# A change to a kernel

A Trainium2 kernel in raw Bass. Each change is traced through the code before it is run; then its result is given, and at the end why.

## The inputs

From the reference program:

~~~python
D_MODEL = 1024
BATCH = 1
SEQ = 256
DEPTH = 2
N_MEM = 256
MLA_HEADS = 4
MLA_Q_RANK = 256
MLA_KV_RANK = 128
MLA_NOPE_DIM = 64
MLA_ROPE_DIM = 32
MLA_V_DIM = 64
FOX_HEADS = 6
FOX_HEAD_DIM = 64
FOX_GATE_BIAS_MEAN = 3.0
DIL_HEADS = 6
DIL_HEAD_DIM = 64
DILATED_PAIRS = ((128, 1), (512, 4), (2048, 16))
D_MIX = MLA_HEADS * MLA_V_DIM + FOX_HEADS * FOX_HEAD_DIM + DIL_HEADS * DIL_HEAD_DIM
IN_SPLITS = (MLA_Q_RANK, MLA_KV_RANK, MLA_ROPE_DIM,
             3 * FOX_HEADS * FOX_HEAD_DIM, FOX_HEADS,
             3 * DIL_HEADS * DIL_HEAD_DIM)
IN_COLS = sum(IN_SPLITS)
XATTN_HEADS = 4
N_EXPERTS = 16
N_GROUPS = 4
EXPERTS_PER_GROUP = N_EXPERTS // N_GROUPS
TOP_K = 2
D_EXPERT = 256
ROPE_THETA = 10000.0
Q_BLOCK = 128
DIL_BLOCK = 64
NORM_EPS = 1e-5
NEG_INF = -1e30
DEEPNORM_ALPHA = (2 * DEPTH) ** 0.25
DEEPNORM_BETA = (8 * DEPTH) ** -0.25
kernel_name = "hybrid_mla_fox_dilated_moe_deepnorm"
~~~

The reference program's inputs, by name, type and shape:

~~~text
x: float32 [1, 256, 1024]
mem: float32 [1, 256, 1024]
positions: int32 [1, 256]
w_in: float32 [2, 1024, 2726]
b_forget: float32 [2, 6]
mla_q_gain: float32 [2, 256]
mla_kv_gain: float32 [2, 128]
mla_w_uq: float32 [2, 256, 384]
mla_w_ukv: float32 [2, 128, 512]
w_mix_out: float32 [2, 1024, 1024]
ln_mix_g: float32 [2, 1024]
ln_mix_b: float32 [2, 1024]
xattn_w_q: float32 [2, 1024, 1024]
xattn_w_kv: float32 [2, 1024, 2048]
xattn_w_o: float32 [2, 1024, 1024]
ln_mem_g: float32 [2, 1024]
ln_mem_b: float32 [2, 1024]
router_w: float32 [1024, 16]
router_bias: float32 [16]
expert_w_gate: float32 [2, 16, 1024, 256]
expert_w_up: float32 [2, 16, 1024, 256]
expert_w_down: float32 [2, 16, 256, 1024]
ln_ffn_g: float32 [2, 1024]
ln_ffn_b: float32 [2, 1024]
~~~

## The kernel

This version passes the check below. Parts that the changes do not touch are left out, as marked.

~~~python
from contextlib import ExitStack
import numpy as np
import concourse.bass as bass
from concourse import mybir
F32 = mybir.dt.float32
F32R = mybir.dt.float32r
I32 = mybir.dt.int32
ALU = mybir.AluOpType
ACT = mybir.ActivationFunctionType
AX = mybir.AxisListType.X
P = 128
MLA_H, FOX_H, DIL_H, X_H = 4, 6, 6, 4
# ... lines 13 to 16 left out
NE, NG, EPG, DE = 16, 4, 4, 256
# ... lines 18 to 21 left out
RAW = 12
SPL = 4
TURNED, VALUED = 3, 4
class Signal:
    def __init__(self, sem, per, ahead=0):
        self.sem, self.per, self.ahead = sem, per, ahead
    def at(self, layer, count):
        return layer * self.per + (self.ahead + count)
def weight_stream(n_layers):
    subs = []
    for l in range(n_layers):
        if l:
# ... lines 34 to 43 stand in the diff
            subs += [(l, f"D{e}", j) for j in range(2)]
    return subs
def build(nc, x, mem, positions, w_in, b_forget, mla_q_gain, mla_kv_gain, mla_w_uq, mla_w_ukv, w_mix_out,
          ln_mix_g, ln_mix_b, xattn_w_q, xattn_w_kv, xattn_w_o, ln_mem_g, ln_mem_b, router_w, router_bias,
          expert_w_gate, expert_w_up, expert_w_down, ln_ffn_g, ln_ffn_b, out):
    _, T, DM = x.shape
    L = w_in.shape[0]
    TT = T // P
    KC = DM // P
# ... lines 53 to 64 left out
    stream = weight_stream(L)
    index = {key: i for i, key in enumerate(stream)}
# ... lines 67 to 74 left out
    landed_value, slot_total = [], [0] * RAW
    for i in range(len(stream)):
        slot_total[i % RAW] += brings(i)
        landed_value.append(slot_total[i % RAW])
    def between(l, first, end):
        return range(index[l, *first], index[l, *end])
    def hi_at(i):
        return i + 1
    def lo_at(i):
# ... lines 84 to 89 stand in the diff
        def sb(name, shape, dt=F32, at=None):
            size = int(np.prod(shape[1:])) * 4
            size = -(-size // 64) * 64
            if at is None:
                at = place[0]
                place[0] += size
            return nc.alloc_sbuf_tensor_at(name, shape, dt, offset=at), at + size
        raw, _ = sb("raw", [P, RAW, 1024])
        w_split, _ = sb("w_split", [P, 2, SPL, 1024], F32R)
        w_hi, w_lo = w_split[:, 0, :, :], w_split[:, 1, :, :]
        xs, _ = sb("xs", [P, TT, DM])
        xT_at = place[0]
        xT_hi, _ = sb("xT_hi", [P, KC, T], F32R)
        xT_lo, _ = sb("xT_lo", [P, KC, T], F32R)
        memT_hi, _ = sb("memT_hi", [P, KC, T], F32R)
        memT_lo, _ = sb("memT_lo", [P, KC, T], F32R)
        gb, _ = sb("gb", [P, 2, DM])
        ident, _ = sb("ident", [P, P])
        causal, _ = sb("causal", [P, 2 * P])
        dilmask, _ = sb("dilmask", [P, 2 * P])
        dilcount, _ = sb("dilcount", [P, 2 * P])
        upto, _ = sb("upto", [P, P], F32R)
        ones, _ = sb("ones", [P, P], F32R)
        cosb, _ = sb("cosb", [P, TT, 32])
        sinb, _ = sb("sinb", [P, TT, 32])
        gains, _ = sb("gains", [P, QR + KVR])
        bforget, _ = sb("bforget", [P, FOX_H])
        rbias, _ = sb("rbias", [P, NE])
        mhalf, _ = sb("mhalf", [P, 4])
        nmean, _ = sb("nmean", [P, 1])
        eps, _ = sb("eps", [P, 1])
        st, _ = sb("st", [P, 8, 4])
        mx, _ = sb("mx", [P, HEADS + X_H, TT])
        nmx, _ = sb("nmx", [P, HEADS + X_H, TT])
        sm, _ = sb("sm", [P, HEADS + X_H, TT])
        sm1, _ = sb("sm1", [P, HEADS, TT])
        ri, _ = sb("ri", [P, HEADS + X_H, TT])
        gates, _ = sb("gates", [P, TT, NE])
        earlier, _ = sb("earlier", [P, EPG, EPG])
        desc4, _ = sb("desc4", [P, TT * NG])
        iota, _ = sb("iota", [P, P])
        ing_r, _ = sb("ing", [P, TT * NG], F32R)
        ing = ing_r[:, :].bitcast(F32)
        g4, _ = sb("g4", [P, TT, EPG])
        posg, _ = sb("posg", [P, TT, NG])
        pos1, _ = sb("pos1", [P, TT])
        gs, _ = sb("gs", [P, NE])
        fl, _ = sb("fl", [P, 2 * NG + 2])
        flag, _ = sb("flag", [1, 2], I32)
        work = place[0]
        mixT_hi, _ = sb("mixT_hi", [P, KC, T], F32R)
        mixT_lo, _ = sb("mixT_lo", [P, KC, T], F32R)
        mq, _ = sb("mq", [P, TT, MLA_H, MLA_D])
        q_work = place[0]
        mk, _ = sb("mk", [P, TT, MLA_H, MLA_D])
        mv, _ = sb("mv", [P, TT, MLA_H, HD])
        fq, _ = sb("fq", [P, TT, FOX_H, FOX_D])
        fk, _ = sb("fk", [P, TT, FOX_H, FOX_D])
        fv, _ = sb("fv", [P, TT, FOX_H, HD])
        dq, _ = sb("dq", [P, TT, DIL_H, HD])
        dk, _ = sb("dk", [P, TT, DIL_H, HD])
        dv, _ = sb("dv", [P, TT, DIL_H, HD])
        kv_work = place[0]
        kTx, _ = sb("kTx", [P, KC, T])
        vx, _ = sb("vx", [P, TT, DM])
        head_work = place[0]
        qkT, _ = sb("qkT", [P, 2, 4 * P])
        probs, _ = sb("probs", [P, 16 * P])
        used = place[0]
        junk, _ = sb("junk", [P, DM], at=head_work)
        lat, _ = sb("lat", [P, TT, QR + KVR], at=head_work)
# ... lines 161 to 165 left out
        assert e6 <= used
        kf, _ = sb("kf", [P, TT, ROPE])
        fz, _ = sb("fz", [P, 4, TT * FOX_H])
        qTx, e4 = sb("qTx", [P, KC, T], at=q_work)
        xg_hi, m0 = sb("xg_hi", [P, KC, NG, P], F32R, at=work)
        xg_lo, m2 = sb("xg_lo", [P, KC, NG, P], F32R, at=m0)
        y_hi, m3 = sb("y_hi", [P, NG, DM], F32R, at=m2)
# ... lines 173 to 178 stand in the diff
        scaled_end, n2 = sb("scaled_end", [P, TT, DM], at=n1)
        assert n2 <= m2
        xs_hi, x1 = sb("xs_hi", [P, TT, DM], F32R, at=m3)
        xs_lo, x2 = sb("xs_lo", [P, TT, DM], F32R, at=x1)
        assert x2 <= m4
        xT_end = xT_at + 4 * 2 * KC * T
        selT, m1a = sb("selT", [P, NG, T], F32R, at=xT_at)
# ... lines 186 to 199 left out
        mem_tok, _ = sb("mem_tok", [P, TT, DM], at=work)
# ... lines 201 to 210 left out
        assert b6 <= used and b3 <= head_work and place[0] <= nc.sbuf_usable_end, (place[0], nc.sbuf_usable_end)
        bank = [ctx.enter_context(nc.psum_tensor(f"bank{i}", [P, 512], F32)) for i in range(8)]
        B_QK, B_S, B_PT, B_O = bank[4], bank[5], bank[6], bank[7]
        def sem(name):
            return ctx.enter_context(nc.semaphore(name))
        def signal(name, per, ahead=0):
# ... lines 217 to 235 stand in the diff
        last_of = {}
        for l_, name, j in stream:
            last_of[name] = max(j, last_of.get(name, 0))
        def job_done(l, name):
            if name in turning:
                return turned.sem, turned.at(l, turning.index(name) + 1)
# ... lines 242 to 247 stand in the diff
        split_free = sem("split_free")
        turned = signal("turned", 7)
        job_a = signal("job_a", evac_a[0][-1])
# ... lines 251 to 310 left out
        ov_in = [sem(f"ov_in{l}") for l in range(L)]
# ... lines 312 to 335 left out
        mem_done = sem("mem_done")
        mem_a = sem("mem_a")
# ... lines 338 to 344 stand in the diff
            assert sum(slots[l]) == len(fill)
            k = 0
            turns.append([])
            for n in slots[l]:
                turns[l].append(fill[k:k + n])
                k += n
            assert len(turns[l]) == HEADS + VALUED
            ahead_of.append(turns[l][1:] + [[index[l, "WO1", 0], index[l, "WO0", 3]]])
# ... lines 353 to 376 left out
        def _(sp):
# ... lines 378 to 380 left out
            def load(i):
                sp.wait_ge(lo_ready, lo_at(i - RAW))
                for dst, src in pieces_of(i):
                    sp.dma_start(dst, src).then_inc(raw_in[i % RAW], 16)
            def pieces_of(i):
                l, name, j = stream[i]
                slot = i % RAW
                row = raw[:, slot, 0:width(i)]
# ... lines 389 to 392 left out
                if name[1:].isdigit() and name[0] == "D":
                    return [(raw[:, slot, :], expert_w_down[l][int(name[1:])][j * P:(j + 1) * P, :])]
                if name in cols:
                    c0, n = cols[name]
                    return [(row.rearrange("p (k n) -> p k n", k=2), feat(w_in[l])[:, 2 * j:2 * j + 2, c0:c0 + n])]
                if name == "UQ":
                    return [(row.rearrange("p (k n) -> p k n", k=2), feat(mla_w_uq[l]))]
                if name == "UKV":
# ... lines 401 to 406 stand in the diff
                           "XO1": (xattn_w_o, 512)}[name]
                return [(row.rearrange("p (k n) -> p k n", k=2), feat(src[l])[:, 2 * j:2 * j + 2, c0:c0 + 512])]
            for i in range(len(stream)):
# ... lines 410 to 416 left out
            sp.wait_ge(x_ready.sem, x_ready.at(L - 1, 5))
            sp.dma_start(out[0][0:P, :], xs[:, 0, :]).then_inc(out_sent, 16)
            sp.wait_ge(end_half.sem, end_half.at(L - 1, 1))
            sp.dma_start(out[0][P:2 * P, 0:DM // 2], xs[:, 1, 0:DM // 2]).then_inc(out_sent, 16)
# ... lines 421 to 436 stand in the diff
            return engine.value_load(flag[0:1, 0:1], min_val=0, max_val=1)
        @block.gpsimd
        def _(pool):
# ... lines 440 to 443 left out
            inv = (np.float32(THETA) ** (-np.arange(32, dtype=np.float32) / np.float32(32))).astype(np.float32)
# ... lines 445 to 498 left out
            def rotate(l, dst, src, n_heads, half, step, n0):
# ... lines 500 to 512 left out
                nc.gpsimd.tensor_tensor(dst[:, :, :, 0:half], t[0], t[1], ALU.subtract).then_inc(rope_step.sem, 1)
                nc.gpsimd.tensor_tensor(dst[:, :, :, half:2 * half], t[2], t[3], ALU.add).then_inc(rope_step.sem, 1)
            def norm(l, n, g_dram, b_dram):
                pool.wait_ge(x_ready.sem, x_ready.at(l, 2 * n))
                pool.nop().then_inc(paused_p, 1)
# ... lines 518 to 520 left out
            def deviation(l):
                for t in range(TT):
                    k = t
                    pool.wait_ge(ln_sq.sem, ln_sq.at(l, k + 1))
                    pool.nop().then_inc(paused_p, 1)
# ... lines 526 to 531 left out
            for l in range(L):
# ... lines 533 to 537 left out
                pool.wait_ge(job_a.sem, job_a.at(l, evac_a[l][job["A"]]))
                pool.nop().then_inc(paused_p, 1)
# ... lines 540 to 548 left out
                pool.wait_ge(job_a.sem, job_a.at(l, evac_a[l][job["UQ"]]))
# ... lines 550 to 556 left out
                for n, (name, q) in enumerate((("DQ", dq), ("DK", dk))):
                    pool.wait_ge(job_a.sem, job_a.at(l, evac_a[l][job[name]]))
# ... lines 559 to 564 left out
                with pool.If(over > 0):
                    pool.wait_ge(split_free, free_at(index[l, f"D{NE - 1}", 1]))
                    pool.nop().then_inc(paused_p, 1)
                    with pool.Fori(0, EPG) as e:
                        pool.wait_ge(ov_used.sem, ov_used.at(l, e))
                        pool.nop().then_inc(paused_p, 1)
# ... lines 571 to 573 left out
                        pool.dma_start(ov_down[:, :, :], feat(expert_w_down[l].rearrange("(g e) k n -> g e k n", g=NG)[which][e])).then_inc(ov_in[l], 16)
        @block.scalar
        def _(act):
# ... lines 577 to 580 left out
            def turn_memory():
                for n in range(4):
                    act.wait_ge(mem_done, n + 1)
                    t, h = n // 2, n % 2
                    nc.scalar.activation(memT_hi[:, 4 * h:4 * h + 4, t * P:(t + 1) * P],
                                         bank[4 + n][:, :].rearrange("p (k m) -> p k m", k=4), ACT.Copy).then_inc(mem_a, 1)
            def wait_job(l, name):
                act.wait_ge(*job_done(l, name))
            def turn_x(l, name, t):
                wait_job(l, name)
                for h, b in enumerate(banks(l, name)):
                    nc.scalar.activation(xT_hi[:, 4 * h:4 * h + 4, t * P:(t + 1) * P],
                                         b[:, :].rearrange("p (k m) -> p k m", k=4), ACT.Copy).then_inc(job_a.sem, 1)
            def turn_later(l):
                for h, b in enumerate(banks(l, "XT1")):
# ... lines 596 to 599 left out
                    nc.scalar.activation(xT_hi[:, 4 * h:4 * h + 4, P:2 * P],
                                         b[:, :].rearrange("p (k m) -> p k m", k=4), ACT.Copy).then_inc(job_a.sem, 1)
            def keep_tokens(l, t):
                act.wait_ge(x_ready.sem, x_ready.at(l, TT + t + 1))
                nc.scalar.activation(xs_hi[:, t, :], xs[:, t, :], ACT.Copy).then_inc(xs_a.sem, 1)
            def copy_job(l, name, dst, w):
                wait_job(l, name)
                for t, b in enumerate(banks(l, name)):
                    nc.scalar.activation(dst(t), w(b), ACT.Copy).then_inc(job_a.sem, 1)
            def heads_of(b, n, d):
                return b[:, 0:n * d].rearrange("p (h d) -> p h d", h=n)
            def evac_qk(l, h):
# ... lines 612 to 616 left out
                nc.scalar.activation(qkT[0:d, qk_slot(h), :], B_QK[0:d, :], ACT.Copy).then_inc(qkT_ready.sem, n)
# ... lines 618 to 631 left out
            def evac_o(l, h):
                if h < HEADS:
                    n = h // 2
                    act.wait_ge(o_done.sem, o_done.at(l, h + 1))
                    nc.scalar.activation(mixT_hi[:, n, :], B_O[:, 0:T], ACT.Copy).then_inc(o_hi.sem, 1)
# ... lines 637 to 642 left out
            def keys(l, name, c0):
                wait_job(l, name)
                for u, b in enumerate(banks(l, name)):
                    nc.scalar.activation(kTx[:, c0 + 2 * u:c0 + 2 * u + 2, :], b[:, :].rearrange("p (c t) -> p c t", c=2),
                                         ACT.Copy).then_inc(job_a.sem, 1)
            def queries(l, name, c0):
                wait_job(l, name)
                for u, b in enumerate(banks(l, name)):
                    nc.scalar.activation(qTx[:, c0 + 2 * u:c0 + 2 * u + 2, :], b[:, :].rearrange("p (c t) -> p c t", c=2),
                                         ACT.Copy).then_inc(job_a.sem, 1)
# ... lines 653 to 666 left out
            def silu_of(l, e, par):
                act.wait_ge(split_free, free_at(index[l, f"U{e}", 3]))
                nc.scalar.activation(silu[:, par, :], bank[par][:, 0:DE], ACT.Silu).then_inc(silu_ready.sem, 1)
            def aT_of(l, e, par):
                act.wait_ge(at_done.sem, at_done.at(l, e + 1))
                nc.scalar.activation(aT_hi[:, par, :, :], bank[2 + par][:, 0:2 * P].rearrange("p (c t) -> p c t", c=2),
                                     ACT.Copy).then_inc(aT_a.sem, 1)
            def y_of(l, g):
                act.wait_ge(split_free, free_at(index[l, f"D{EPG * g + EPG - 1}", 1]))
                for h in range(2):
                    nc.scalar.activation(y_hi[:, g, 512 * h:512 * h + 512], bank[4 + h][:, :], ACT.Copy).then_inc(y_a.sem, 1)
# ... lines 678 to 688 left out
            for l in range(L):
# ... lines 690 to 703 left out
                for t, b in enumerate(banks(l, "A")):
                    for g, (c0, n) in enumerate(((0, QR), (QR, KVR))):
                        nc.scalar.activation(junk[:, t * 512 + c0:t * 512 + c0 + n], b[:, c0:c0 + n], ACT.Square,
                                             scale=float(n) ** -0.5, accum_out=sm1[:, g, t:t + 1]).then_inc(job_a.sem, 1)
                    nc.scalar.activation(kf[:, t, :], b[:, QR + KVR:A_W], ACT.Copy).then_inc(job_a.sem, 1)
# ... lines 709 to 718 left out
                for t, b in enumerate(banks(l, "LT")):
                    nc.scalar.activation(latT_hi[:, :, t * P:(t + 1) * P],
                                         b[:, 0:3 * P].rearrange("p (k m) -> p k m", k=3), ACT.Copy).then_inc(job_a.sem, 1)
                for i in range(first + 14, first + 17):
                    split_hi(act, i)
                copy_job(l, "UQ", lambda t: mq[:, t, :, :], lambda b: heads_of(b, MLA_H, MLA_D))
                for i in range(first + 17, first + 19):
# ... lines 726 to 731 stand in the diff
                    for i in ahead_of[l][s]:
                        split_hi(act, i)
                    if index[l, "FQ", 3] in turns[l][s]:
                        copy_job(l, "FQ", lambda t: fq[:, t, :, 0:HD], lambda b: heads_of(b, FOX_H, HD))
                    if index[l, "DQ", 3] in turns[l][s]:
# ... lines 737 to 743 stand in the diff
                    if s < HEADS and not (in_pair(s) and s % 2):
                        evac_qk(l, s)
# ... lines 746 to 749 left out
                for i in range(index[l, "WO1", 1], index[l, "XQ0", 0]):
                    split_hi(act, i)
# ... lines 752 to 773 left out
                split_hi(act, index[l, "XO1", 0])
                split_hi(act, index[l, "XO1", 1])
# ... lines 776 to 778 left out
                for i in range(index[l, "XO1", 2], index[l, "RT", 0]):
                    split_hi(act, i)
                square(l, 1, 0)
# ... lines 782 to 787 stand in the diff
                square(l, 1, 1)
                deviation(l, 1, 1)
                ahead(ACT.Exp, 3)
                for h, b in enumerate(banks(l, "XT1c")):
# ... lines 792 to 795 left out
                    nc.scalar.activation(xT_hi[:, 4 * h:4 * h + 4, P:2 * P],
                                         b[:, :].rearrange("p (k m) -> p k m", k=4), ACT.Copy).then_inc(job_a.sem, 1)
                split_hi(act, u)
                wait_job(l, "RT")
                nc.scalar.activation(rt[:, 0::15, :].rearrange("p a (t e) -> p t a e", t=TT),
                                     banks(l, "RT")[0][:, 0:2 * TT * NE].rearrange("p (t a e) -> p t a e", t=TT, a=2),
# ... lines 802 to 807 stand in the diff
                    act.wait_ge(xg_done.sem, xg_done.at(l, f + 1))
                    nc.scalar.activation(xg_hi[:, f, :, :].rearrange("p g s -> p (g s)"), bank[XG_BANKS[f]][:, :],
                                         ACT.Copy).then_inc(xg_a.sem, 1)
                for i in range(u + 4, u + 7):
                    split_hi(act, i)
                silu_of(l, 0, 0)
                split_hi(act, u + 7)
                act.wait_ge(selT_done.sem, selT_done.at(l, 1))
                for k in range(2):
                    nc.scalar.activation(selT[:, 2 * k:2 * k + 2, :], bank[6 + k][:, :].rearrange("p (g t) -> p g t", g=2),
                                         ACT.Copy).then_inc(selT_a.sem, 1)
# ... lines 819 to 838 left out
                with act.If(over < 1):
                    act.nop().then_inc(ov_silu.sem, ov_silu.per)
# ... lines 841 to 845 left out
        def _(dve):
# ... lines 847 to 851 left out
            dve.nop().then_inc(lo_ready, RAW)
            def make_angles():
# ... lines 854 to 874 left out
                dve.nop().then_inc(angles, 1)
# ... lines 876 to 891 left out
            def wait_job(l, name):
                dve.wait_ge(*job_done(l, name))
# ... lines 894 to 896 left out
            def turn_half(l, name, t, h):
                dve.wait_ge(job_a.sem, job_a.at(l, evac_a[l][job[name]] - 1 + h))
                hi = xT_hi[:, 4 * h:4 * h + 4, t * P:(t + 1) * P]
# ... lines 900 to 908 left out
            def softmax_max(l, h):
                dve.wait_ge(s_done.sem, s_done.at(l, h + 1))
                if h < HEADS:
                    if h >= 3:
                        dve.wait_ge(pt_done.sem, pt_done.at(l, free_turns(h)))
                    dve.nop().then_inc(paused_v, 1)
# ... lines 915 to 928 left out
            def softmax_norm(l, h):
                dve.wait_ge(e_ready.sem, e_ready.at(l, 2 * h + 2))
                if MLA_H + FOX_H <= h < HEADS:
                    dve.nop().then_inc(paused_v, 1)
# ... lines 933 to 940 left out
                for t in range(TT):
                    sl = (slice(0, P) if t == 0 else slice(P, 3 * P)) if h < HEADS else slice(t * T, (t + 1) * T)
                    nc.vector.tensor_scalar(probs_of(h)[:, sl], probs_of(h)[:, sl], ri[:, h, t:t + 1], None, ALU.mult)\
# ... lines 944 to 949 stand in the diff
                nc.vector.tensor_copy(turned_of(h), B_PT[:, 0:w]).then_inc(pT_ready.sem, 1)
            def evac_o(l, h):
                n_ = h // 2 if h < HEADS else h - HEADS // 2
                dve.wait_ge(o_hi.sem, o_hi.at(l, n_ + 1))
                if h < HEADS:
                    o, b = slice(h // 2, h // 2 + 1), B_O[:, 0:T].unsqueeze(1)
# ... lines 956 to 978 left out
            def add_second(l, n_, name):
                wait_job(l, name)
                for t, b in enumerate(banks(l, name)):
                    add(l, n_, t, 1, b[:, :], job_v)
                    dve.wait_ge(job_v.sem, job_v.at(l, evac_v[l][job[name]] - 1 + t))
# ... lines 984 to 1032 left out
            def router_groups(l):
                q[0] = 0
                step = stepper(l)
                dve.wait_ge(job_a.sem, job_a.at(l, evac_a[l][job["RT"]]))
# ... lines 1037 to 1106 left out
            def aT_of(l, e, par):
                dve.wait_ge(aT_a.sem, aT_a.at(l, e + 1))
                nc.vector.tensor_tensor(aT_lo[:, par, :, :], bank[2 + par][:, 0:2 * P].rearrange("p (c t) -> p c t", c=2),
                                        aT_hi[:, par, :, :].bitcast(F32), ALU.subtract).then_inc(aT_v.sem, 1)
            def y_of(l, g):
                for h in range(2):
                    dve.wait_ge(y_a.sem, y_a.at(l, g * 2 + (h + 1)))
                    hi, lo = y_hi[:, g, :], y_lo[:, g, :]
# ... lines 1115 to 1117 left out
            def further_tokens(l):
# ... lines 1119 to 1127 left out
                nc.vector.tensor_copy(ov_selT[:, :], bank[6][:, 0:T]).then_inc(ov_kept.sem, 1)
# ... lines 1129 to 1131 left out
                dve.nop().then_inc(paused_v, 1)
# ... lines 1133 to 1155 left out
            for l in range(L):
# ... lines 1157 to 1175 left out
                for t, b in enumerate(banks(l, "A")):
                    for g_, (c0, w) in enumerate(((0, QR), (QR, KVR))):
                        nc.vector.scalar_tensor_tensor(lat[:, t, c0:c0 + w], b[:, c0:c0 + w], sm1[:, 2 + g_, t:t + 1],
                                                       gains[:, c0:c0 + w], ALU.mult, ALU.mult).then_inc(job_v.sem, 1)
                for i in range(first + 8, first + 12):
                    split_lo(dve, i)
                for t, b in enumerate(banks(l, "FV")):
                    dve.wait_ge(job_a.sem, job_a.at(l, evac_a[l][job["FV"]] - 1 + t))
                    nc.vector.tensor_tensor(fz[:, 0, t * FOX_H:(t + 1) * FOX_H], b[:, FOX_H * HD:FOX_H * HD + FOX_H],
                                            bforget[:, :], ALU.add).then_inc(job_v.sem, 1)
                dve.wait_ge(job_v.sem, job_v.at(l, evac_v[l][job["FV"]]))
# ... lines 1187 to 1193 left out
                for t, b in enumerate(banks(l, "LT")):
                    dve.wait_ge(job_a.sem, job_a.at(l, evac_a[l][job["LT"]] - 1 + t))
# ... lines 1196 to 1266 left out
                evac_o(l, HEADS + 2)
                evac_o(l, HEADS + 3)
# ... lines 1269 to 1280 stand in the diff
                scale(l, 1, 1)
                norm_halves(l, 1, 1, x_half)
# ... lines 1283 to 1332 left out
                with dve.If(over < 1):
                    for s_ in (ov_picked, ov_kept, ov_act, ov_aT_in, ov_y_in):
                        dve.nop().then_inc(s_.sem, s_.per)
# ... lines 1336 to 1342 left out
        def _(pe):
# ... lines 1344 to 1349 left out
                        ins = nc.tensor.transpose(bank[4 + n][:, k * P:(k + 1) * P], mem_tok[:, t, f * P:(f + 1) * P], ident[:, :])
                    ins.then_inc(mem_done, 1)
# ... lines 1352 to 1357 stand in the diff
                nc.tensor.matmul(o, lhs[0], rhs[1], start=False, stop=False, skip_group_check=shared)
                return nc.tensor.matmul(o, lhs[1], rhs[0], start=False, stop=last, skip_group_check=shared)
            def ready(l, name):
                n = job[name]
                if jobs[n][1]:
                    pe.wait_ge(job_a.sem, job_a.at(l, evac_a[l][n]))
                if jobs[n][2]:
                    pe.wait_ge(job_v.sem, job_v.at(l, evac_v[l][n]))
            def open_job(l, name):
                before = held_by(l, name)
                if before:
# ... lines 1369 to 1375 stand in the diff
                parts = sub_in(index[l, name, j])
                chunks = chunks or KC
                for k in range(per):
                    kc = per * j + k
                    r = tuple(v[:, k * w:(k + 1) * w] for v in parts)
                    for t, b in enumerate(banks(l, name)):
                        lhs = tuple(v[:, kc, t * P:(t + 1) * P] for v in xhl)
                        ins = product(b[:, 0:w], lhs, r, kc == 0, kc == chunks - 1)
                ins.then_inc(split_free, 1)
            def columns(l, name, j, xhl):
                if j == 0:
                    open_job(l, name)
                parts = sub_in(index[l, name, j])
                for k in range(2):
                    kc = 2 * j + k
                    r = tuple(v[:, kc, :] for v in xhl)
                    for cb in range(4):
                        lhs = tuple(v[:, k * 512 + cb * P:k * 512 + (cb + 1) * P] for v in parts)
                        ins = product(banks(l, name)[cb // 2][:, (cb % 2) * T:(cb % 2 + 1) * T], lhs, r,
                                      kc == 0 and cb % 2 == 0, kc == KC - 1 and cb % 2 == 1, shared=True)
                ins.then_inc(split_free, 1)
            xT, memT, mixT, latT = (xT_hi, xT_lo), (memT_hi, memT_lo), (mixT_hi, mixT_lo), (latT_hi, latT_lo)
            KINDS = {"MK0": (columns, memT), "MK1": (columns, memT), "ME1": (columns, memT), "XQ0": (columns, xT), "XQ1": (columns, xT),
# ... lines 1399 to 1406 stand in the diff
                    pe.wait_ge(o_lo.sem, o_lo.at(l, HEADS // 2 + j + 1))
                if name in KINDS:
# ... lines 1409 to 1419 left out
            def high_first(l, name, turned_by):
                open_job(l, name)
                w_parts = sub_in(index[l, name, 0])
                for t_ in turned_by:
                    pe.wait_ge(job_a.sem, job_a.at(l, evac_a[l][job[t_]]))
                for high in (True, False):
# ... lines 1426 to 1428 left out
                    for kc in range(2):
                        for cb in range(4):
                            o = banks(l, name)[cb // 2][:, (cb % 2) * T:(cb % 2 + 1) * T]
                            hi, lo = (v[:, kc * 512 + cb * P:kc * 512 + (cb + 1) * P] for v in w_parts)
# ... lines 1433 to 1439 left out
                ins.then_inc(split_free, 1)
            def keep_busy(n):
                for _ in range(n):
                    nc.tensor.matmul(bank[7][:, :], ones[:, :], memT_hi[:, 0:2, :].rearrange("p k t -> p (k t)"),
                                     start=True, stop=True)
# ... lines 1445 to 1447 left out
            def head_qk(l, h):
# ... lines 1449 to 1462 left out
                if in_pair(h):
                    if in_pair(h - 1):
                        pe.wait_ge(s_masked.sem, s_masked.at(l, 2 * h))
                    pe.nop().then_inc(paused_t, 1)
                for n, v in enumerate((q, k)):
                    for t in range(TT):
                        c0 = (2 * n + t) * P
# ... lines 1470 to 1547 left out
            def experts_up(l, e, js):
                for j in js:
                    if e == 0:
                        pe.wait_ge(xg_v.sem, xg_v.at(l, 2 * j + 2))
                    parts = sub_in(index[l, f"U{e}", j])
                    for k in range(2):
                        kc = 2 * j + k
                        lhs = tuple(v[:, kc, e // EPG, :] for v in (xg_hi, xg_lo))
                        r = tuple(v[:, k * 512:(k + 1) * 512] for v in parts)
                        ins = product(bank[e % 2][:, :], lhs, r, kc == 0, kc == KC - 1)
                    ins.then_inc(split_free, 1)
# ... lines 1559 to 1564 left out
            def experts_down(l, e):
                par, first, last = e % 2, e % EPG == 0, e % EPG == EPG - 1
                pe.wait_ge(aT_v.sem, aT_v.at(l, e + 1))
                for c_ in range(2):
                    parts = sub_in(index[l, f"D{e}", c_])
                    for h in range(2):
                        if e and first and c_ == 0:
                            pe.wait_ge(y_v.sem, y_v.at(l, (e // EPG - 1) * 2 + h + 1))
                        lhs = (aT_hi[:, par, c_, :], aT_lo[:, par, c_, :])
                        r = tuple(v[:, 512 * h:512 * (h + 1)] for v in parts)
                        ins = product(bank[4 + h][:, :], lhs, r, first and c_ == 0, last and c_ == 1)
                    ins.then_inc(split_free, 1)
            def expert_turn(l, e):
                experts_up(l, e + 1, (0,))
                if e == 0:
                    place_gates(l)
                experts_up(l, e + 1, (1,))
                turn_a(l, e, e % 2)
# ... lines 1583 to 1589 stand in the diff
                        ins = nc.tensor.matmul(bank[4 + t][:, 0:NG], (ones if s < t else upto)[:, :],
                                               ing_r[:, s * NG:(s + 1) * NG], start=s == 0, stop=s == t)
                    if t == 0:
                        ins.then_inc(ranked.sem, 1)
                for s in range(TT):
# ... lines 1595 to 1600 stand in the diff
                for f in range(KC):
                    if XG_BANKS[f] == 5:
                        pe.wait_ge(counted_over.sem, counted_over.at(l, 1))
# ... lines 1604 to 1606 left out
                for f in range(KC):
# ... lines 1608 to 1641 left out
            def further_tokens(l):
                pe.wait_ge(y_v.sem, y_v.at(l, 2 * NG))
                pe.wait_ge(ov_picked.sem, ov_picked.at(l, 1 + TT))
                pe.nop().then_inc(paused_t, 1)
# ... lines 1646 to 1656 left out
                pe.nop().then_inc(paused_t, 1)
# ... lines 1658 to 1673 left out
                pe.nop().then_inc(paused_t, 1)
# ... lines 1675 to 1678 left out
            for l in range(L):
# ... lines 1680 to 1704 left out
                pe.wait_ge(job_v.sem, job_v.at(l, evac_v[l][job["XT1"]] - 1))
# ... lines 1706 to 1749 left out
                for i in range(index[l, "WO1", 0], index[l, "MV1", 3]):
# ... lines 1751 to 1754 left out
                high_first(l, "XQ0", ("XT0b", "XT1b"))
                for j in range(1, 4):
# ... lines 1757 to 1763 stand in the diff
                head_turn(l, HEADS)
                gemm(index[l, "XQ1", 2])
                ready(l, "MV1")
# ... lines 1767 to 1770 left out
                ready(l, "XQ1")
# ... lines 1772 to 1783 left out
                for t, b in enumerate(banks(l, "XO1")):
                    for j in range(4):
                        if t == 0:
                            out_parts[j] = sub_in(index[l, "XO1", j])
                        for k in range(2):
                            kc = 2 * j + k
                            lhs = tuple(v[:, kc, t * P:(t + 1) * P] for v in mixT)
                            r = tuple(v[:, k * 512:(k + 1) * 512] for v in out_parts[j])
                            ins = product(b[:, :], lhs, r, kc == 0, kc == KC - 1)
                        if t == 1:
                            ins.then_inc(split_free, 1)
# ... lines 1795 to 1798 left out
                open_job(l, "RT")
                for j in range(2):
                    sub_in(index[l, "RT", j])
# ... lines 1802 to 1808 stand in the diff
                        c = slice((kc % 4) * NE, (kc % 4 + 1) * NE)
                        nc.tensor.matmul(logits[:, o:o + 2 * NE], xT_hi[:, kc, t * P:(t + 1) * P], w_split[:, :, slot, c],
                                         start=t == 0 and kc == 0, stop=False, skip_group_check=True)
                    pe.wait_ge(job_v.sem, job_v.at(l, evac_v[l][job[name]] - 1 + h))
                    for kc in chunks:
                        c = slice((kc % 4) * NE, (kc % 4 + 1) * NE)
                        ins = nc.tensor.matmul(logits[:, o:o + NE], xT_lo[:, kc, t * P:(t + 1) * P], w_hi[:, slot, c],
# ... lines 1816 to 1822 stand in the diff
                    if f == KC // 2:
                        pe.wait_ge(x_ready.sem, x_ready.at(l, 4))
                    ins = nc.tensor.transpose(banks(l, "XT1c")[f // 4][:, (f % 4) * P:(f % 4 + 1) * P],
                                              xs[:, 1, f * P:(f + 1) * P], ident[:, :])
                    if f == KC // 2 - 1:
# ... lines 1828 to 1832 left out
                ins.then_inc(split_free, 2)
# ... lines 1834 to 1846 left out
                with pe.If(over < 1):
                    for s_, n in ((ov_gathered, 1), (ov_upped, EPG), (ov_turned, EPG), (ov_used, EPG)):
                        pe.nop().then_inc(s_.sem, n)
# ... lines 1850 to 1867 left out
~~~

## The check

Each version is built for the chip and then run in the instruction-level simulator with its race detector on. The run must end, and the outputs must be finite and agree with the reference within bounds. A version can fail by a data race, a semaphore race, a deadlock, NaN or inf, wrong values, a read of memory that it has not written, or a refusal by the build. The simulator fills memory that was never written with NaN and refuses most reads of bytes that still belong to an earlier tile.

## Change 1, to the kernel above

~~~diff
--- before.py
+++ after.py
@@ -34,10 +34,14 @@
             subs += [(l, "ME1", j) for j in range(4)]
         for name, js in (("A", range(4)), ("FV", range(4)), ("FK", range(4)), ("FQ", range(2)), ("UQ", range(1)),
                          ("UKV", range(1)), ("FQ", range(2, 4)), ("DQ", range(4)), ("DK", range(4)), ("DV", range(4)),
-                         ("MK0", range(4)), ("MK1", range(0 if l else 4)), ("MV0", range(4)), ("WO0", range(3)), ("WO1", range(1)), ("WO0", range(3, 4)), ("WO1", range(1, 4)),
+                         ("MK0", range(0 if l else 4)), ("MK1", range(0 if l else 4)), ("MH1", range(2 if l else 0)), ("MV0", range(4)), ("WO0", range(3)), ("WO1", range(1)), ("WO0", range(3, 4)), ("WO1", range(1, 4)),
                          ("MV1", range(4)), ("XQ0", range(4)), ("XQ1", range(4)), ("XO0", range(4)), ("XO1", range(4)),
                          ("RT", range(2)), ("U0", range(4))):
+            if name == "RT" and l + 1 < n_layers:
+                subs += [(l + 1, "MH0", 0)]
             subs += [(l, name, j) for j in js]
+            if name == "RT" and l + 1 < n_layers:
+                subs += [(l + 1, "MH0", 1)]
         for e in range(NE):
             if e + 1 < NE:
                 subs += [(l, f"U{e + 1}", j) for j in range(4)]
@@ -84,6 +88,13 @@
         return RAW + i + 1
     def free_at(i):
         return SPL + i + 1
+    ring = [i for i, key in enumerate(stream) if key[1] != "MH0"]
+    turn_of = {i: n for n, i in enumerate(ring)}
+    def slot_of(i):
+        return turn_of[i] % SPL
+    def slot_freed(i):
+        n = turn_of[i] - SPL
+        return free_at(ring[n]) if n >= 0 else SPL
     with ExitStack() as ctx:
         base = -(-nc.sbuf_base // 64) * 64
         place = [base]
@@ -173,6 +184,9 @@
         y_lo, m4 = sb("y_lo", [P, NG, DM], F32R, at=m3)
         sel, m5 = sb("sel", [P, TT, NG * P], F32R, at=m4)
         assert m5 <= used
+        early, m2b = sb("early", [P, 2, 2, 1024], F32R, at=m0)
+        assert m2b <= m2 and m5 <= used - 2 * T * 4
+        kept, _ = sb("kept", [P, 2, T], at=used - 2 * T * 4)
         rt, m6 = sb("rt", [P, 16, TT * NE], at=m2)
         assert m6 <= m3
         junk_end, n1 = sb("junk_end", [P, DM], at=work)
@@ -217,19 +231,19 @@
             return Signal(sem(name), per, ahead)
         jobs = [("XT0", 2, 2, 0), ("XT1", 2, 2, 1), ("A", 6, 4, 0), ("FV", 2, 2, 1), ("FK", 0, 2, 0), ("LT", 2, 6, 1),
                 ("UQ", 2, 0, 2), ("UKV", 0, 4, 1), ("ME1", 2, 0, 3), ("FQ", 2, 0, 0), ("DQ", 2, 0, 1), ("DK", 2, 0, 0), ("DV", 0, 2, 1),
-                ("MK0", 2, 0, 0), ("MK1", 2, 0, 1), ("MV0", 0, 2, 0), ("WO0", 0, 2, 1), ("WO1", 0, 2, 0),
+                ("MK0", 2, 0, 0), ("MK1", 2, 0, 1), ("MH1", 2, 0, 0), ("MV0", 0, 2, 0), ("WO0", 0, 2, 1), ("WO1", 0, 2, 0),
                 ("XT0b", 2, 2, 3), ("XT1b", 2, 2, 2), ("MV1", 0, 2, 1), ("XQ0", 2, 0, 0), ("XQ1", 2, 0, 1),
                 ("XO0", 0, 2, 0), ("XO1", 0, 0, 1), ("XT0c", 2, 2, 0), ("XT1c", 2, 2, 1), ("RT", 1, 0, 2)]
         job = {name: n for n, (name, _, _, _) in enumerate(jobs)}
         def left_out(l):
-            return "MK1" if l else "ME1"
+            return ("MK0", "MK1") if l else ("ME1", "MH1")
         def pair_in(l, name, k):
             return 1 - k if l and k < 2 and job[name] >= job["MV0"] else k
         pair = [{name: pair_in(l, name, k) for name, _, _, k in jobs} for l in range(L)]
         def held_by(l, name):
-            return next((m for m, _, _, _ in reversed(jobs[:job[name]]) if m != left_out(l) and pair[l][m] == pair[l][name]), None)
+            return next((m for m, _, _, _ in reversed(jobs[:job[name]]) if m not in left_out(l) and pair[l][m] == pair[l][name]), None)
         def evacuations(l, k):
-            return np.cumsum([0 if j[0] == left_out(l) else j[k] for j in jobs]).tolist()
+            return np.cumsum([0 if j[0] in left_out(l) else j[k] for j in jobs]).tolist()
         evac_a, evac_v = ([evacuations(l, k) for l in range(L)] for k in (1, 2))
         XG_BANKS = (0, 6, 7, 2, 3, 1, 5, 4)
         turning = ["XT0", "XT1", "LT", "XT0b", "XT1b", "XT0c", "XT1c"]
@@ -242,6 +256,9 @@
             return split_free, free_at(index[l, name, last_of[name]])
         def banks(l, name):
             return [bank[2 * pair[l][name]], bank[2 * pair[l][name] + 1]]
+        early_done = signal("early_done", 1)
+        early_kept = signal("early_kept", 1)
+        keys_moved = signal("keys_moved", 1, 1)
         raw_in = [sem(f"raw_in{i}") for i in range(RAW)]
         hi_ready = sem("hi_ready")
         lo_ready = sem("lo_ready")
@@ -338,7 +355,7 @@
         mem_v = sem("mem_v")
         out_sent = sem("out_sent")
         feat = lambda w: w.rearrange("(k p) n -> p k n", p=P)
-        slots = [[3, 2, 2] + [2, 1] * 4 + [1, 2] + [1] * 7] + [[3, 2, 2, 2] + [1] * 16] * (L - 1)
+        slots = [[3, 2, 2] + [2, 1] * 4 + [1, 2] + [1] * 7] + [[2, 2, 2] + [1] * 17] * (L - 1)
         turns, ahead_of = [], []
         for l in range(L):
             fill = list(between(l, ("FQ", 2), ("WO1", 0)))
@@ -401,6 +418,9 @@
                     return [(row, mla_w_ukv[l])]
                 if name == "RT":
                     return [(row.rearrange("p (k n) -> p k n", k=4), feat(router_w)[:, 4 * j:4 * j + 4, :])]
+                if name in ("MH0", "MH1"):
+                    c0 = 0 if name == "MH0" else 256
+                    return [(row.rearrange("p (k n) -> p k n", k=4), feat(xattn_w_kv[l])[:, 4 * j:4 * j + 4, c0:c0 + 256])]
                 src, c0 = {"MK0": (xattn_w_kv, 0), "MK1": (xattn_w_kv, 512), "ME1": (xattn_w_kv, 512), "MV0": (xattn_w_kv, 1024),
                            "MV1": (xattn_w_kv, 1536), "WO0": (w_mix_out, 0), "WO1": (w_mix_out, 512),
                            "XQ0": (xattn_w_q, 0), "XQ1": (xattn_w_q, 512), "XO0": (xattn_w_o, 0),
@@ -421,16 +441,21 @@
             sp.wait_ge(x_ready.sem, x_ready.at(L - 1, 6))
             sp.dma_start(out[0][P:2 * P, DM // 2:DM], xs[:, 1, DM // 2:DM]).then_inc(out_sent, 16)
             sp.wait_ge(out_sent, 48)
+        def halves_of(i):
+            if stream[i][1] == "MH0":
+                return early[:, 0, stream[i][2], :], early[:, 1, stream[i][2], :]
+            return w_hi[:, slot_of(i), :], w_lo[:, slot_of(i), :]
         def split_hi(act, i):
             w = width(i)
             act.wait_ge(raw_in[i % RAW], landed_value[i])
-            act.wait_ge(split_free, free_at(i - SPL))
-            nc.scalar.activation(w_hi[:, i % SPL, 0:w], raw[:, i % RAW, 0:w], ACT.Copy).then_inc(hi_ready, 1)
+            if i in turn_of:
+                act.wait_ge(split_free, slot_freed(i))
+            nc.scalar.activation(halves_of(i)[0][:, 0:w], raw[:, i % RAW, 0:w], ACT.Copy).then_inc(hi_ready, 1)
         def split_lo(dve, i):
             w = width(i)
             dve.wait_ge(hi_ready, hi_at(i))
-            nc.vector.tensor_tensor(w_lo[:, i % SPL, 0:w], raw[:, i % RAW, 0:w],
-                                    w_hi[:, i % SPL, 0:w].bitcast(F32), ALU.subtract).then_inc(lo_ready, 1)
+            hi, lo = halves_of(i)
+            nc.vector.tensor_tensor(lo[:, 0:w], raw[:, i % RAW, 0:w], hi[:, 0:w].bitcast(F32), ALU.subtract).then_inc(lo_ready, 1)
         def overflow(engine, l, paused):
             engine.wait_ge(flag_ready.sem, flag_ready.at(l, 3))
             engine.nop().then_inc(paused, 1)
@@ -726,6 +751,7 @@
                     split_hi(act, i)
                 if l:
                     act.wait_ge(split_free, free_at(index[l, "UKV", 0]))
+                    nc.scalar.activation(kTx[:, 0:2, :], kept[:, :, :], ACT.Copy).then_inc(keys_moved.sem, 1)
                     keys(l, "ME1", 4)
                 nc.scalar.activation(st[:, 7, 1:2], mhalf[:, 0:1], ACT.Exp).then_inc(warmed, 1)
                 for s in range(HEADS + VALUED):
@@ -737,7 +763,12 @@
                         copy_job(l, "DQ", lambda t: dq[:, t, :, :], lambda b: heads_of(b, DIL_H, HD))
                     if index[l, "DK", 3] in turns[l][s]:
                         copy_job(l, "DK", lambda t: dk[:, t, :, :], lambda b: heads_of(b, DIL_H, HD))
-                    if index[l, "MK0", 3] in turns[l][s]:
+                    if l and index[l, "MH1", 1] in turns[l][s]:
+                        wait_job(l, "MH1")
+                        for u in range(2):
+                            nc.scalar.activation(kTx[:, 2 + u, :], banks(l, "MH1")[0][:, u * T:(u + 1) * T], ACT.Copy)\
+                                .then_inc(job_a.sem, 1)
+                    if l == 0 and index[l, "MK0", 3] in turns[l][s]:
                         keys(l, "MK0", 0)
                     if l == 0 and index[l, "MK1", 3] in turns[l][s]:
                         keys(l, "MK1", 4)
@@ -782,6 +813,8 @@
                 deviation(l, 1, 0)
                 for j in range(2):
                     split_hi(act, index[l, "RT", j])
+                if l + 1 < L:
+                    split_hi(act, index[l + 1, "MH0", 1])
                 turn_x(l, "XT0c", 0)
                 u = index[l, "U0", 0]
                 keep_tokens(l, 0)
@@ -802,6 +835,10 @@
                                      ACT.Exp, scale=-1.0).then_inc(job_a.sem, 1)
                 keep_tokens(l, 1)
                 nc.scalar.activation(st[:, 7, 0:1], mhalf[:, 0:1], ACT.Silu).then_inc(warmed, 1)
+                if l + 1 < L:
+                    act.wait_ge(early_done.sem, early_done.at(l, 1))
+                    nc.scalar.activation(kept[:, :, :], bank[7][:, :].rearrange("p (c t) -> p c t", c=2), ACT.Copy)\
+                        .then_inc(early_kept.sem, 1)
                 for i in range(u + 1, u + 4):
                     split_hi(act, i)
                 for f in range(KC):
@@ -944,6 +981,8 @@
                         .then_inc(p_ready.sem, 1)
             def evac_pT(l, h):
                 dve.wait_ge(pt_done.sem, pt_done.at(l, h + 1))
+                if h == 1:
+                    dve.wait_ge(keys_moved.sem, keys_moved.at(l, 0))
                 if h >= 2:
                     dve.wait_ge(o_done.sem, o_done.at(l, HEADS if h == HEADS + 1 else h - 1))
                 w = 3 * P if h < HEADS else 4 * P
@@ -1269,12 +1308,16 @@
                 split_lo(dve, index[l, "XO1", 2])
                 add_first(l, 1, "XO0")
                 split_lo(dve, index[l, "XO1", 3])
+                if l + 1 < L:
+                    split_lo(dve, index[l + 1, "MH0", 0])
                 dve.wait_ge(tile_done.sem, tile_done.at(l, 1))
                 add_tile(l, 0)
                 scale(l, 1, 0)
                 norm_x(l, 1, 0)
                 for j in range(2):
                     split_lo(dve, index[l, "RT", j])
+                if l + 1 < L:
+                    split_lo(dve, index[l + 1, "MH0", 1])
                 turn_half(l, "XT0c", 0, 0)
                 wait_job(l, "XO1")
                 add_tile(l, 1)
@@ -1352,6 +1395,7 @@
             pe.wait_ge(ident_in, 2)
             pe.nop().then_inc(split_free, SPL)
             pe.nop().then_inc(ov_used.sem, 1)
+            pe.nop().then_inc(keys_moved.sem, 1)
             pe.nop().then_inc(x_ready.sem, 2)
             def product(o, lhs, rhs, first, last, shared=False):
                 nc.tensor.matmul(o, lhs[0], rhs[0], start=first, stop=False, skip_group_check=shared)
@@ -1369,7 +1413,7 @@
                     ready(l, before)
             def sub_in(i):
                 pe.wait_ge(lo_ready, lo_at(i))
-                return w_hi[:, i % SPL, :], w_lo[:, i % SPL, :]
+                return halves_of(i)
             def rows(l, name, j, xhl, w, chunks=None, per=2):
                 if j == 0:
                     open_job(l, name)
@@ -1399,8 +1443,23 @@
                      "MV0": (rows, memT, 512), "MV1": (rows, memT, 512), "WO0": (rows, mixT, 512),
                      "WO1": (rows, mixT, 512), "XO0": (rows, mixT, 512), "XO1": (rows, mixT, 512),
                      "A": (rows, xT, A_W)}
+            def half_columns(l, name, j, b):
+                parts = sub_in(index[l, name, j])
+                for k in range(4):
+                    kc = 4 * j + k
+                    r = tuple(v[:, kc, :] for v in memT)
+                    for cb in range(2):
+                        lhs = tuple(v[:, k * T + cb * P:k * T + (cb + 1) * P] for v in parts)
+                        ins = product(b[:, cb * T:(cb + 1) * T], lhs, r, kc == 0 and cb == 0, kc == KC - 1 and cb == 1, shared=True)
+                ins.then_inc(split_free, 1)
+                return ins
             def gemm(i):
                 l, name, j = stream[i]
+                if name == "MH1":
+                    if j == 0:
+                        open_job(l, name)
+                    half_columns(l, name, j, banks(l, name)[0])
+                    return
                 if name == "WO0":
                     pe.wait_ge(o_lo.sem, o_lo.at(l, 2 * j + 2))
                 if name == "XO0":
@@ -1583,7 +1642,11 @@
                 experts_up(l, e + 1, (2, 3))
                 experts_down(l, e)
             def gather(l):
-                keep_busy(11)
+                if l + 1 < L:
+                    half_columns(l + 1, "MH0", 1, bank[7])
+                    pe.nop().then_inc(early_done.sem, 1)
+                else:
+                    keep_busy(11)
                 pe.wait_ge(route.sem, route.at(l, group_at))
                 for t in range(TT):
                     for s in range(t + 1):
@@ -1595,6 +1658,8 @@
                     ins = nc.tensor.matmul(bank[5][:, NG:2 * NG], ones[:, :], ing_r[:, s * NG:(s + 1) * NG],
                                            start=s == 0, stop=s == TT - 1, skip_group_check=True)
                 ins.then_inc(ranked.sem, 1)
+                if l + 1 < L:
+                    pe.wait_ge(early_kept.sem, early_kept.at(l, 1))
                 keep_busy(2)
                 pe.wait_ge(sel_ready.sem, sel_ready.at(l, 1))
                 pe.wait_ge(xs_a.sem, xs_a.at(l, 1))
@@ -1757,7 +1822,8 @@
                     gemm(index[l, "XQ0", j])
                 gemm(index[l, "XQ1", 0])
                 ready(l, "XQ0")
-                ready(l, "MK1")
+                ready(l, "MH1" if l else "MK1")
+                pe.wait_ge(keys_moved.sem, keys_moved.at(l, 0))
                 head_scores(l, HEADS)
                 gemm(index[l, "XQ1", 1])
                 head_scores(l, HEADS + 1)
@@ -1802,7 +1868,7 @@
                 logits = banks(l, "RT")[0]
                 def score_tokens(t, h, name):
                     chunks = range(4 * h, 4 * h + 4)
-                    slot = index[l, "RT", h] % SPL
+                    slot = slot_of(index[l, "RT", h])
                     o = 2 * NE * t
                     pe.wait_ge(job_a.sem, job_a.at(l, evac_a[l][job[name]] - 1 + h))
                     for kc in chunks:
@@ -1816,7 +1882,10 @@
                                                start=False, stop=t == TT - 1 and kc == KC - 1, skip_group_check=True)
                     return ins
                 score_tokens(0, 0, "XT0c")
-                keep_busy(6)
+                if l + 1 < L:
+                    half_columns(l + 1, "MH0", 0, bank[7])
+                else:
+                    keep_busy(6)
                 pe.wait_ge(x_half.sem, x_half.at(l, 1))
                 pe.wait_ge(tile_added.sem, tile_added.at(l, TT))
                 for f in range(KC):
~~~

### Trace

1. The hunks in order:
- Stream: layer 1 loses MK0, gains MH1 (2 pieces); MH0 pieces 0 and 1 of layer 1 stand around RT in layer 0.
- `ring`, `turn_of`, `slot_of`, `slot_freed`: w_split slots skip MH0.
- SBUF: `early` at m0, `kept` in the last 2048 bytes before `used`.
- Jobs: MH1 added, `left_out` becomes a tuple.
- Signals early_done, early_kept, keys_moved.
- `slots` for layer 1; DMA pieces for MH0 and MH1; `halves_of`, split_hi, split_lo.
- ACT: kept to kTx[0:2], MH1 to kTx[2:4], split of MH0 1, bank 7 to kept.
- DVE: wait in evac_pT(1), two MH0 low splits.
- PE: keys_moved start, half_columns, MH1 in gemm, MH0 in RT and gather, waits, RT slot.

2. Turn counts. Layer 1 fill: FQ 2, DQ 4, DK 4, DV 4, MH1 2, MV0 4, WO0 3 = 23. `[2, 2, 2] + [1] * 17` sums to 23 and has 20 entries, equal to HEADS + VALUED = 16 + 4. Both asserts hold.

3. Stream order against the counters. Near RT: XO1 0..3, MH0 0, RT 0, RT 1, MH0 1, U0 0. ACT: `range(index[l, "XO1", 2], index[l, "RT", 0])` takes XO1 2, XO1 3, MH0 0; then RT 0, RT 1, MH0 1, later u. DVE: XO1 3, MH0 0, RT 0, RT 1, MH0 1. Both match. PE releases XO1, then MH0 0 inside the RT scoring, then `ins.then_inc(split_free, 2)` for RT, then MH0 1 in gather, then U0. free_at(i) therefore still means what it did, and `wait_job(l, "RT")` counts through RT 1.

4. Ring slots. U0 0 comes four ring turns after XO1 2; slot_freed gives free_at(XO1 2), and the slot's last reader was XO1 2. The first four pieces wait for SPL, given by the starting nop. RT uses slot_of for both split and read. This closes.

5. Does `early` overwrite something live? m0 = work + 8*4*128*4 = work + 16384, the start of mq; early's 16384 bytes cover mq and qTx (q_work = m0 + 3072, 8192 bytes). The high write of MH0 0 follows split_hi(XO1 3) on ACT, which waits for XO0 3 to be released. XO0 3 waits `o_lo` for the last cross head, so the scores reading qTx are past. junk_end and scaled_end end at work + 12288, below m0. xg_lo, which shares early, is subtracted only after later gather matmuls, behind the reader on PE. Closed on the printed lines.

6. `kept` is the last quarter of probs (8192 bytes). m5 is asserted below it. If turned_of(1) is that quarter, `if h == 1: dve.wait_ge(keys_moved.sem, ...)` guards it. keys_moved: the starting nop gives 1, at(0,0) = 1; ACT's increment in layer 1 gives 2, at(1,0) = 2. The layout of the hidden scratch and of turned_of is left out, so nothing is claimed from it.

7. MH1 job. In layer 1 it holds pair 0 after DK; MV0 is on pair 1 and WO0 moves to pair 0, so `held_by` of WO0 is MH1 and waits its two ACT evacuations. The count 2 in jobs matches the loop of two activations. Columns 256..511 land in kTx[2:4], MH0's columns 0..255 in kTx[0:2], ME1's in kTx[4:8]. Values are right. PE waits both MH1 and keys_moved before head_scores(HEADS).

8. Flags in half_columns. start only at kc 0, cb 0: this clears the whole 2 KiB bank; cb 1 writes columns 256..511 with clear bits, so it overwrites and then accumulates. Pieces 0 and 1 continue in bank 7. The printed writers between them use XT1c's banks and bank 4; bank 7 is rewritten by keep_busy(2) only after early_kept. B_O in bank 7 was evacuated before XO0 3, as in step 5.

9. The hand-over of bank 7 to ACT. Producer:
`half_columns(l + 1, "MH0", 1, bank[7])`
`pe.nop().then_inc(early_done.sem, 1)`
Consumer:
`act.wait_ge(early_done.sem, early_done.at(l, 1))`
`nc.scalar.activation(kept[:, :, :], bank[7][:, :]...`
Does the nop's increment show that the last matmul has landed? The matmul carries `ins.then_inc(split_free, 1)`; the nop carries early_done, with no PE wait on split_free between them. The Trainium skill's PSUM page gives exactly this sequence, matmul then nop with increment, as not safe: the sequencer waits only for dispatch, so the increment can fire while the matmul is in flight.

10. Can another ACT wait cover it? Before the read, ACT has waited for, among others: raw_in and free_at(XO1 2) in split_hi(u); free_at(RT 1) in wait_job RT, one count below MH0 1; x_ready in keep_tokens, which comes from the normalisation. None of these counts MH0 1. The next split_hi (u+1) stands after the read, and its slot is XO1 3. DVE's waits feeding x_ready depend on XO1, not MH0 1. So the last of the 16 × 3 matmuls of piece 1 (4 chunks, 2 blocks, 3 products: 24 in fact) write bank 7 with nothing ordering them before the activation.

11. Correction of the count in step 10: piece 1 holds 24 matmuls, not 48. The finding stands: each writes 256 columns on 128 partitions of bank 7, and ACT reads all 512 columns. The same skill page calls a TensorE write with a ScalarE read in one bank and quadrant a collision.

12. Other waits. Could early_done deadlock? PE reaches gather after RT, needing lo_ready of MH0 1, which DVE gives before its XT0c work; ACT has split it before turn_x. No cycle. The reverse direction is fine: early_kept rides on the activation itself. The starting nop for keys_moved publishes no data and is harmless.

13. Weighing. Indices, slots, counts and values agree. The one open access is ACT's read of bank 7 behind a nop increment, present in layer 0 on each run. The forecast is a data race reported there; the remaining doubt is whether the simulator treats a PE nop as following completion, and the hidden scratch around `kept`.

Verdict before the run: it fails with a data race (chance of passing: 27 in 100).

### Result

The version failed with a data race.

~~~text
PsumBankConflict: PSUM bank conflict (core 0): Activation READ(bank7) and the earlier PE WRITE(bank7) both use PSUM bank 7, partitions 0-31, and nothing orders them: the earlier instruction is PE instruction #1411 and engine Activation is only synchronized with PE instructions through #1387.
Prior Instruction I-6845 :  PE Matmult out=[dt.float32@bank7_set+256:[[512, 128], [1, 256]]] in=[dt.float32r@memT_hi_54_set+1792:[[2048, 128], [1, 256]], dt.float32r@early_117_set+3968:[[4096, 128], [1, 128]]] start_tensor_calc=False stop_tensor_calc=True tile_size=(128, 128) tile_position=(0, 0)  update:S[split_free]++1
Current Instruction I-1739 : ACT Activation wait:S[early_done]>=1 out=[dt.float32@kept_118_set:[[512, 128], [1, 512]]] in=[dt.float32@bank7_set:[[512, 128], [1, 512]], 0, 1, 0] func=ActivationFunctionType.Copy  update:S[early_kept]++1
~~~

## Trying a fix

Steps 9 to 11 found it: #1411 is the 24th and last matmul of MH0 1, and #1387, 24 earlier, the point `wait_job(l, "RT")` vouches for. ACT's read needs that matmul's own completion; its `split_free` increment supplies it, so the nop and `early_done` can go.

~~~diff
--- before.py
+++ after.py
@@ -257,5 +257,4 @@
         def banks(l, name):
             return [bank[2 * pair[l][name]], bank[2 * pair[l][name] + 1]]
-        early_done = signal("early_done", 1)
         early_kept = signal("early_kept", 1)
         keys_moved = signal("keys_moved", 1, 1)
@@ -837,5 +836,5 @@
                 nc.scalar.activation(st[:, 7, 0:1], mhalf[:, 0:1], ACT.Silu).then_inc(warmed, 1)
                 if l + 1 < L:
-                    act.wait_ge(early_done.sem, early_done.at(l, 1))
+                    act.wait_ge(split_free, free_at(index[l + 1, "MH0", 1]))
                     nc.scalar.activation(kept[:, :, :], bank[7][:, :].rearrange("p (c t) -> p c t", c=2), ACT.Copy)\
                         .then_inc(early_kept.sem, 1)
@@ -1645,5 +1644,4 @@
                 if l + 1 < L:
                     half_columns(l + 1, "MH0", 1, bank[7])
-                    pe.nop().then_inc(early_done.sem, 1)
                 else:
                     keep_busy(11)
~~~

`split_free` reaches `free_at` of MH0 1 only with the last matmul's completion: the releases follow the stream, XO1, MH0 0, RT's two, MH0 1, then U0. `silu_of` reads its bank behind the same kind of wait. ACT split MH0 1 earlier, so no new cycle arises. The doubt left is a second fault that the stop hid, likeliest in left-out scratch overlapping `kept` before layer 1 moves it to `kTx`. Chance of passing: 77 in 100.

The patched version failed with a data race.

~~~text
RaceCondition: Single-core race (core 0)
WRITE(w_split_50) without proper synchronization with prior op WRITE(w_split_50) which is Activation instruction #391, but this WRITE is only synchronized with Activation instructions through #386.
Prior Instruction I-2257 : ACT Activation wait:S[split_free]>=193 out=[dt.float32r@w_split_50_set+2048:[[8192, 128], [1, 768]]] in=[dt.float32@raw_49_set:[[12288, 128], [1, 768]], 0, 1, 0] func=ActivationFunctionType.Copy  update:S[hi_ready]++1
Current Instruction I-2266 : ACT Activation wait:S[split_free]>=193 out=[dt.float32r@w_split_50_set+2048:[[8192, 128], [1, 768]]] in=[dt.float32@raw_49_set:[[12288, 128], [1, 768]], 0, 1, 0] func=ActivationFunctionType.Copy  update:S[hi_ready]++1
~~~

### A second try, on top of the first

The bank 7 report is gone; a second fault, which the first hid, now shows. Both ACT writes cover slot 2 of `w_hi`, 768 wide, behind `split_free` 193. `free_at(188)` is 193, and 188 is layer 1's UQ 0. Four ring turns later stands DQ 0, stream index 192, turn 190, slot 2. So DQ 0 is split twice. `range(first + 17, first + 19)` splits FQ 3 and DQ 0 before the turns if `first` is A 0, likely since UQ is split from `first + 14`. Turn 0 must therefore hold three pieces. The changed `[2, 2, 2] + [1] * 17` gives it two, so `ahead_of[1][0]` names DQ 0 again. The repair needs a leading 3, a sum of 23 and 20 entries.

~~~diff
--- before.py
+++ after.py
@@ -355,5 +355,5 @@
         out_sent = sem("out_sent")
         feat = lambda w: w.rearrange("(k p) n -> p k n", p=P)
-        slots = [[3, 2, 2] + [2, 1] * 4 + [1, 2] + [1] * 7] + [[2, 2, 2] + [1] * 17] * (L - 1)
+        slots = [[3, 2, 2] + [2, 1] * 4 + [1, 2] + [1] * 7] + [[3, 2] + [1] * 18] * (L - 1)
         turns, ahead_of = [], []
         for l in range(L):
~~~

`[3, 2] + [1] * 18` sums to 23 over 20 turns. Turn 0 takes FQ 2, FQ 3 and DQ 0, so the ahead splits begin at DQ 1 and each piece is split once. The first two turns match those of the passing kernel, and from turn 3 on nothing moves against the change. What remains is the left-out turn code and scratch near `kept`, where layer 1 has not yet been run through. Chance of passing: 76 in 100.

The patched version passed the check.

With both mends in, ACT's read of bank 7 is ordered behind the last matmul, the second write of DQ 0 is gone, and the check reports nothing else; the patched version was not run on a chip. The slots hunk was not run alone. A signal and a nop go. "Turn 0 must therefore hold three pieces" is too strong: ending the splits before the turns, on ACT and on DVE, before DQ 0 in layer 1 would also avoid the double split. The second cause leans on the left-out `first`.

## Why change 1 failed

The rule for bank 7 is in the Trainium skill's PSUM page: an increment on a trailing nop is not a completion signal. Matmuls complete in program order, so the increment on the last one covers the piece. Before the change no such hand-over stood here: `keep_busy(11)` filled bank 7 for no reader, and MK0 reached `kTx` through `wait_job`, which counts `split_free`.

The second rule is that each piece that the turns take is split once, either by the range before the turns or by `ahead_of`. So turn 0 has to end where that range ends. Before the change the leading 3 in `slots` kept the two in step. The asserts test only the sum and the number of turns, so they let the leading 2 through.

A chip would be exposed to the first fault too: the same page says the increment can fire while the matmul is in flight, and a TensorE write with a ScalarE read in one bank and quadrant raises `PSUM_COLLISION`, mostly with wrong data read. That was not run.

The trace in hindsight. Step 9 decided the first fault, with step 10 ruling out other cover. Step 10 is false in "the last of the 16 × 3 matmuls", as step 11 corrects. Its statement on what feeds `x_ready` rested partly on left-out lines. The first result settles step 13's doubt whether the simulator treats a PE nop as completion: it does not.

Step 2 checked the sum and the number of turns but not turn 0 against `range(first + 17, first + 19)`, and so missed the second fault. Step 13 is therefore false in "Indices, slots, counts and values agree" and in "The one open access". Step 6 left the scratch layout and `turned_of` open; the pass of the patched version shows no checker fault there.

To carry over. When a change hands a PSUM bank from TensorE to another engine, check that some wait of the reader counts the completion of the last matmul. An increment on that matmul, on a later matmul or on a drain behind it shows this; one on a nop behind it does not, unless TensorE first waits for the matmul's completion or drains. When it recuts a schedule, check the first turn against the pieces that fixed ranges prepare before it, not just the sum.
